# A change to a kernel

A Trainium2 kernel in Tile. Each change is traced through the code before it is run; then its result is given, and at the end why.

## The inputs

From the reference program:

~~~python
D_MODEL = 1024
BATCH = 1
SEQ = 512
DEPTH = 2
GRID_W = 64
CTX_LEN = 256
N_MOD = 9
D_FF = ((8 * D_MODEL // 3 + 127) // 128) * 128
EPS = 1e-6
N_GROUPS = 4
GROUP_W = D_MODEL // N_GROUPS
MIX_W = N_GROUPS * GROUP_W
CONV_K = 31
LN_EPS = 1e-5
LRU_BLOCKS = 4
LRU_CONV_K = 4
LRU_C = 8.0
RWKV_HEAD = 64
RWKV_HEADS = GROUP_W // RWKV_HEAD
DECAY_LORA = 64
AAA_LORA = 64
GATE_LORA = 128
GN_EPS = 64e-5
QK_NOPE = 64
QK_ROPE = 32
V_HEAD = 64
MLA_HEADS = GROUP_W // V_HEAD
Q_LORA = 256
KV_LORA = 128
ROPE_BASE = 10000.0
Q_BLOCK = 128
SM_SCALE = (QK_NOPE + QK_ROPE) ** -0.5
A_COLS = 2 * GROUP_W
B_COLS = 2 * GROUP_W
C_COLS = 3 * GROUP_W + DECAY_LORA + AAA_LORA + GATE_LORA
D_COLS = Q_LORA + KV_LORA + QK_ROPE
IN_COLS = A_COLS + B_COLS + C_COLS + D_COLS
IN_SPLITS = (A_COLS, A_COLS + B_COLS, A_COLS + B_COLS + C_COLS)
RWKV_SPLITS = (GROUP_W, 2 * GROUP_W, 3 * GROUP_W, 3 * GROUP_W + DECAY_LORA,
               3 * GROUP_W + DECAY_LORA + AAA_LORA)
~~~

The reference program's inputs, by name, type and shape:

~~~text
x: float32 [1, 512, 1024]
c: float32 [1, 1024]
ctx: float32 [1, 256, 1024]
c_ctx: float32 [1024]
ada_w: float32 [2, 1024, 9216]
ada_b: float32 [2, 9216]
ffn1_w13: float32 [2, 1024, 5632]
ffn1_w2: float32 [2, 2816, 1024]
ffn2_w13: float32 [2, 1024, 5632]
ffn2_w2: float32 [2, 2816, 1024]
w_in: float32 [2, 1024, 2464]
w_out: float32 [2, 1024, 1024]
cv_dw_w: float32 [2, 31, 256]
cv_dw_b: float32 [2, 256]
cv_ln_g: float32 [2, 256]
cv_ln_b: float32 [2, 256]
lru_conv_w: float32 [2, 4, 256]
lru_conv_b: float32 [2, 256]
lru_wa: float32 [2, 2, 4, 64, 64]
lru_ba: float32 [2, 2, 256]
lru_wx: float32 [2, 2, 4, 64, 64]
lru_bx: float32 [2, 2, 256]
lru_lambda: float32 [2, 2, 256]
rwkv_mu_prev: float32 [2, 1024]
rwkv_mu_next: float32 [2, 1024]
rwkv_w0: float32 [2, 2, 256]
rwkv_w_up: float32 [2, 2, 64, 256]
rwkv_a0: float32 [2, 2, 256]
rwkv_a_up: float32 [2, 2, 64, 256]
rwkv_g_up: float32 [2, 128, 256]
rwkv_k_k: float32 [2, 256]
rwkv_k_a: float32 [2, 256]
rwkv_r_k: float32 [2, 4, 64]
rwkv_gn_g: float32 [2, 256]
rwkv_gn_b: float32 [2, 256]
mla_q_norm: float32 [2, 256]
mla_w_uq: float32 [2, 256, 384]
mla_kv_norm: float32 [2, 128]
mla_w_ukv: float32 [2, 128, 512]
final_norm: float32 [1024]
~~~

## The kernel

This version passes the check below. Parts that the changes do not touch are left out, as marked.

~~~python
import math
from contextlib import ExitStack, contextmanager, nullcontext
from itertools import chain
import concourse.bass as bass
import concourse.tile as tile
from concourse import mybir
from concourse._compat import with_exitstack
F32 = mybir.dt.float32
F32R = mybir.dt.float32r
AF = mybir.ActivationFunctionType
ALU = mybir.AluOpType
PSUM = bass.MemoryType.PSUM
D = 1024
NX = 512
NC = 256
NT = NX + NC
DEPTH = 2
DFF = 2816
EPS = 1e-6
LN_EPS = 1e-5
GN_EPS = 64e-5
SM_SCALE = 96.0 ** -0.5
EH = math.exp(-0.5)
CH = 64
BL = 16
MS = 4 * (BL * 64 + BL)
C_ID = 0
C_MO = 128
C_ML = C_MO + 256
C_I16 = C_ML + 128
C_RS = C_I16 + 256
C_RP = C_RS + 256
C_N = C_RP + 512
PROWS = [
# ... lines 35 to 40 left out
NPR = sum(n for _, n in PROWS)
ARGS = ["cst", "cc", "prm", "x", "ctx", "ada_w", "ffn1_w13", "ffn1_w2", "ffn2_w13", "ffn2_w2", "w_in", "w_rope", "w_out",
# ... lines 43 to 70 left out
def arrange(inp):
    import numpy as np
    a = {"cst": shape_constants()}
    L = DEPTH
# ... lines 75 to 102 left out
def fl(t):
    return t.rearrange("p a t -> p (a t)")
def dhalf(t, h):
    return bass.AP(tensor=t.tensor, offset=t.offset + h * MS, ap=[[64, 64], [2 * MS, 4], [1, 64]])
def ddiag(t):
    return bass.AP(tensor=t.tensor, offset=t.offset, ap=[[MS // 4, 32], [64, BL], [1, BL]])
def upto(g, blocks):
    for end in g:
        blocks -= end
        yield
        if not blocks:
            return
def some(g, n):
    for _ in g:
        for _ in range(n - 1):
            next(g, None)
        yield
def merge(*gens):
    end = object()
    while gens:
        gens = [g for g in gens if next(g, end) is not end]
def seg(t, s):
    return t if s is None else t[:, 128:384] if s == 0 else t.rearrange("p (b t) -> p b t", t=128)[:, 0::3, :]
def like(t, s):
    return t.rearrange("p (b t) -> p b t", t=128) if s == 1 else t
class Unit:
    def __init__(self, **k):
        self.__dict__.update(k)
class Stream:
    def __init__(self, name, n, i):
        self.name, self.n, self.i = name, n, i
        self.x = None
        self.segs = [0, 1] if n == NX else [None]
class Net:
    def __init__(self, ctx, tc, ins, out):
        self.tc, self.nc = tc, tc.nc
        self.ins, self.out = ins, out
        self.n = 0
        self.spl = 4
        self.pool_splits = False
        P = lambda name, bufs=1, **k: ctx.enter_context(tc.tile_pool(name=name, bufs=bufs, **k))
        self.cst = P("cst")
# ... lines 145 to 148 left out
        self.dz = [self.drm.tile([8, MS], F32, name=f"dz{i}") for i in range(6)]
        self.ndz = 0
        self.wide = self.alone = False
        self.held = {}
        self.resc = self.hold("resc", "right")
        self.psg = P("psg", 3, space=PSUM)
        self.wb = self.piece = None
        self.psm = P("psm", 1, space=PSUM)
        self.half = 0
        self.psc = P("psc", 1, space=PSUM)
        self.ps2 = P("ps2", 1, space=PSUM)
        self.sx = Stream("x", NX, 0)
        self.sc = Stream("ctx", NC, 1)
    def nm(self, s):
        self.n += 1
        return f"{s}_{self.n}"
    def hold(self, name, side="left"):
        self.held[name] = self.pool(name, side)
        return self.held[name].__enter__()
    def drop(self, *names):
        for name in names:
            self.held.pop(name).__exit__(None, None, None)
    def weights(self, side="left", raw=3, hi=2, lo=2):
        self.deepw = hi == 4
        self.wbufs = {"raw": raw, "whi": hi, "wlo": lo}
        self.wts = self.hold("wts", side)
    def pG(self):
        return self.psg.tile([128, 512], F32, tag="g", name=self.nm("pg"))
    def pM(self, h=None):
        if self.wide:
            return self.pG()
        if h is None:
            h = self.half = 1 - self.half
        return self.psm.tile([128, 512], F32, tag=f"m{h}", name=self.nm("pm"))
    def pC(self):
        return self.psc.tile([128, 512], F32, tag="c", name=self.nm("pc"))
    def p2(self):
        return self.ps2.tile([128, 1024], F32, tag="t", name=self.nm("pt"))
    def pool(self, name, side="left"):
        return self.tc.tile_pool(name=self.nm(name), bufs=1, side=side, reuse_waits="tile")
    def setup(self):
        nc = self.nc
        self.c = self.cst.tile([128, C_N], F32, name="cst")
        self.ident = self.c[:, C_ID:C_ID + 128]
        def ones(name, v, block=False):
            t = self.cst.tile([128, 128], F32, name=name)
            if block:
                nc.vector.memset(t, 0.0)
                nc.vector.memset(t[0:64, 0:64], v)
                nc.vector.memset(t[64:128, 64:128], v)
            else:
                nc.vector.memset(t, v)
            return t
        self.on = ones("on", 1.0)
        self.bo = ones("bo", 1.0, True)
        def cvec(name, v):
            t = self.cst.tile([128, 1], F32, name=name)
            nc.vector.memset(t, v)
            return t
# ... lines 208 to 210 left out
        self.svf = [self.cst.tile([128, 2, 64], F32, name=f"svf{d}") for d in range(2)]
        self.hfin = self.cst.tile([128, 4], F32, name="hfin")
        self.kTc = self.cst.tile([96, 4, NC], F32, name="kTc")
        self.vtc = self.cst.tile([128, 2, 256], F32, name="vtc")
        with self.pool("ld") as ld:
            cv = ld.tile([128, 16], F32, name="cv")
            nc.sync.dma_start(out=cv, in_=self.ins["cc"])
            nc.sync.dma_start(out=self.ident, in_=self.ins["cst"][:, 0:128])
            th = ld.tile([128, 16], F32, name="cth")
            nc.scalar.activation(out=th, in_=cv, func=AF.Tanh, scale=0.5)
            nc.vector.scalar_tensor_tensor(out=cv, in0=th, scalar=1.0, in1=cv, op0=ALU.add, op1=ALU.mult)
            self.cT = self.cst.tile([128, 8, 32], F32, name="cT")
# ... lines 223 to 225 left out
        self.P, self.M = [], []
    def constants(self):
        nc = self.nc
        nc.sync.dma_start(out=self.c[:, 128:], in_=self.ins["cst"][:, 128:])
        with self.pool("ld") as ld:
            zt = ld.tile([128, MS // 16], F32, name="zero")
            nc.gpsimd.memset(zt, 0.0)
            for t in self.dz:
                nc.sync.dma_start(out=bass.AP(tensor=t.tensor, offset=t.offset, ap=[[MS // 16, 128], [1, MS // 16]]), in_=zt)
    def load(self, S):
        S.xx = (self.res if S.i == 0 else self.resc).tile([128, 8, S.n], F32, name=S.name)
        S.x = [S.xx[:, c, :] for c in range(8)]
        src = self.ins[S.name].rearrange("(c p) n -> p c n", p=128)
        for c in range(0, 8, 2):
            self.nc.sync.dma_start(out=S.xx[:, c:c + 2, :], in_=src[:, c:c + 2, :])
    def params(self, l):
        nc = self.nc
        at = self.par.tile([128, NPR + 80], F32, name=f"pr{l}")
        nc.sync.dma_start(out=at, in_=self.ins["prm"][l])
        pt, bt = at, at[:, NPR:]
        off, o = {}, 0
        for name, n in PROWS:
            off[name] = o
            o += n
        pr = {"bt": bt}
        V = nc.vector
        def g(name, i=0, n=1):
            return pt[:, off[name] + i:off[name] + i + n]
        pr["g"] = g
        d = self.par.tile([128, 64], F32, name=f"der{l}")
        q = 0
        def new(n):
            nonlocal q
            q += n
            return d[:, q - n:q]
        for key, name, n in (("hba", "lru_ba", 4), ("hbx", "lru_bx", 4), ("hw0", "rwkv_w0", 4), ("ha0", "rwkv_a0", 4),
                             ("hka", "rwkv_k_a", 2), ("hlg", "cv_ln_g", 2), ("hlb", "cv_ln_b", 2)):
            pr[key] = new(n)
            V.tensor_scalar(out=pr[key], in0=g(name, 0, n), scalar1=0.5, scalar2=None, op0=ALU.mult)
        pr["c0"] = new(8)
        V.tensor_tensor(out=pr["c0"], in0=g("rwkv_mu_prev", 0, 8), in1=g("rwkv_mu_next", 0, 8), op=ALU.add)
        V.tensor_scalar(out=pr["c0"], in0=pr["c0"], scalar1=-1.0, scalar2=1.0, op0=ALU.mult, op1=ALU.add)
        pr["ka1"] = new(2)
        V.tensor_scalar(out=pr["ka1"], in0=pr["hka"], scalar1=-1.0, scalar2=1.0, op0=ALU.mult, op1=ALU.add)
        lam = g("lru_lambda", 0, 4)
        e, m = new(4), new(4)
        pr["s4"], pr["n4"] = new(4), new(4)
        V.tensor_scalar(out=m, in0=lam, scalar1=-1.0, scalar2=0.0, op0=ALU.mult, op1=ALU.max)
        V.scalar_tensor_tensor(out=e, in0=m, scalar=2.0, in1=lam, op0=ALU.mult, op1=ALU.add)
        nc.scalar.activation(out=e, in_=e, func=AF.Exp, scale=-1.0)
        nc.scalar.activation(out=e, in_=e, func=AF.Ln, bias=1.0)
        V.tensor_tensor(out=e, in0=e, in1=m, op=ALU.add)
        V.tensor_scalar(out=pr["s4"], in0=e, scalar1=4.0, scalar2=None, op0=ALU.mult)
        V.tensor_scalar(out=pr["n4"], in0=e, scalar1=-4.0, scalar2=None, op0=ALU.mult)
        dw = self.par.tile([128, 62], F32, name=f"dw{l}")
        V.tensor_scalar(out=dw, in0=g("cv_dw_w", 0, 62), scalar1=0.5, scalar2=None, op0=ALU.mult)
        pr["dw"] = dw
        self.P.append(pr)
    def ada(self, l):
        nc = self.nc
        mod = self.par.tile([128, 72, 2], F32, name=f"mod{l}")
        sc = self.par.tile([128, 40, 2], F32, name=f"msc{l}")
        sh = lambda i: (lambda c, s: mod[:, i * 8 + c, s:s + 1])
        dv = lambda o: (lambda c, s: sc[:, o + c, s:s + 1])
        self.M.append({"sh": [sh(0), sh(3), sh(6)], "sc": [dv(0), dv(8), dv(16)], "g": [dv(24), sh(5), dv(32)]})
        derived = {1: (0, 1.0, 1.0), 4: (8, 1.0, 1.0), 7: (16, 1.0, 1.0), 2: (24, 0.5, 0.0), 8: (32, 0.5, 0.0)}
        for i0, n in ((0, 2), (2, 1), (3, 2), (5, 1), (6, 2), (8, 1)):
            nj = n * 2
            pa = self.aps()
            for k in range(8):
                for h in range(n):
                    w = self.araw()
                    c0 = (i0 + h) * 1024
                    self.piece = nc.sync.dma_start(out=w, in_=self.ins["ada_w"][l, k * 128:(k + 1) * 128, c0:c0 + 1024]).ins
                    with self.tc.high_priority():
                        for j in range(h * 2, h * 2 + 2):
                            nc.tensor.matmul(pa[j * 32:(j + 1) * 32, :], self.cT[:, k, :], w[:, (j % 2) * 512:(j % 2) * 512 + 512],
                                             start=(k == 0), stop=(k == 7))
                    yield False
            if len(self.P) == l:
                self.params(l)
            row = self.araw()[:, 0:512]
            nc.scalar.copy(out=row[0:nj * 32], in_=pa[0:nj * 32])
            pt = self.aps()
            R = nj * 32
            for i in range(4):
                nc.tensor.transpose(pt[:, i * 128:i * 128 + R], row[0:R, i * 128:(i + 1) * 128], self.ident[0:R, 0:R])
            src = pt.rearrange("p (i j s) -> p i j s", i=4, s=32)
            dst = mod[:, i0 * 8:(i0 + n) * 8, :].rearrange("p (j i) s -> p i j s", i=4)
            b = self.P[l]["bt"][:, i0 * 8:(i0 + n) * 8].rearrange("p (j i) -> p i j", i=4)
            for s in range(2):
                nc.vector.tensor_tensor(out=dst[:, :, :, s], in0=src[:, :, 0:nj, s], in1=b, op=ALU.add)
            for i in range(i0, i0 + n):
                if i in derived:
                    o, a, c = derived[i]
                    nc.vector.tensor_scalar(out=sc[:, o:o + 8, :], in0=mod[:, i * 8:i * 8 + 8, :], scalar1=a, scalar2=c, op0=ALU.mult, op1=ALU.add)
            yield True
    def colsum(self, ones, tiles, N, ps=None):
        ps = self.pM() if ps is None else ps
        for i, t in enumerate(tiles):
            self.nc.tensor.matmul(ps[:, 0:N], ones, t[:, 0:N], start=(i == 0), stop=(i == len(tiles) - 1))
        return ps
    def root(self, r, sums, n, eps):
        if eps is None:
            self.nc.vector.tensor_scalar(out=r, in0=sums, scalar1=1e-24, scalar2=None, op0=ALU.max)
            self.nc.scalar.activation(out=r, in_=r, func=AF.Sqrt)
        else:
            self.nc.scalar.activation(out=r, in_=sums, func=AF.Sqrt, scale=1.0 / n, bias=eps)
        self.nc.vector.reciprocal(out=r, in_=r)
    def rstd(self, tiles, N, groups, n, eps, tag="r", h=None):
        nc = self.nc
        nb, G = N // 128, groups
        ones = self.on if G == 1 else self.bo
        ps = self.pM(h)
        sums = ps[:, 0:nb * G]
# ... lines 341 to 343 left out
        r = self.small.tile([128, 8], F32, tag=tag, name=self.nm("r"), bufs=2)[:, 0:nb * G]
# ... lines 345 to 350 left out
    def meansq(self, pool, S, s, bank=None):
        nc, N = self.nc, NC
        T = lambda tag, bufs=1: pool.tile([128, N], F32, tag=tag, name=self.nm(tag), bufs=bufs)
        sqs, accs = [], [T("nacc", 3) for _ in range(2)]
# ... lines 355 to 366 left out
    def norm(self, pool, hs, l, i, S, bank=None):
        nc = self.nc
        M, st = self.M[l], S.i
        for s in S.segs:
            rs = self.meansq(pool, S, s, bank)
            for c in range(8):
                t = like(pool.tile([128, NC], F32, tag="nt", name=self.nm("nt"), bufs=2), s)
                hi, lo = [seg(hs[c][:, q, :], s) for q in range(2)]
                nc.vector.scalar_tensor_tensor(out=t, in0=seg(S.x[c], s), scalar=M["sc"][i](c, st), in1=like(rs, s), op0=ALU.mult, op1=ALU.mult)
                nc.scalar.activation(out=hi, in_=t, func=AF.Identity, bias=M["sh"][i](c, st))
                nc.vector.scalar_tensor_tensor(out=lo, in0=t, scalar=M["sh"][i](c, st), in1=hi.bitcast(F32), op0=ALU.add, op1=ALU.subtract)
            yield
    def htiles(self, pool, S):
        return [pool.tile([128, 2, S.n], F32R, tag="h", name=self.nm("h"), bufs=8) for _ in range(8)]
    def loadw(self, src, new=None):
        _, nk, ncol = src.shape
        raw = (new or self.wtile)("raw", F32)
        self.nc.sync.dma_start(out=raw[:, 0:nk * ncol].rearrange("p (k c) -> p k c", k=nk), in_=src)
        return self.splitw(raw, nk, ncol, new)
    def wtile(self, tag, dt):
        return self.wts.tile([128, 1024], dt, tag=tag, name=self.nm(tag), bufs=self.wbufs[tag])
    def rawtile(self):
        return self.wtile("raw", F32)
    def splitw(self, raw, nk, ncol, new=None):
        nc = self.nc
        hi, lo = [(new or self.wtile)(t, F32R) for t in ("whi", "wlo")]
        n = nk * ncol
        nc.scalar.copy(out=hi[:, 0:n], in_=raw[:, 0:n])
        self.spl += 1
        eng = nc.gpsimd if self.spl % 3 == 0 or self.pool_splits else nc.vector
        with self.tc.high_priority():
            eng.tensor_tensor(out=lo[:, 0:n], in0=raw[:, 0:n], in1=hi[:, 0:n].bitcast(F32), op=ALU.subtract)
        return hi[:, 0:n].rearrange("p (k c) -> p k c", k=nk), lo[:, 0:n].rearrange("p (k c) -> p k c", k=nk)
    def gemm(self, W, c0, m, hs, N, ps=None, s=None, first=True, last=True):
        ps = self.pG() if ps is None else ps
        nk = len(hs)
        todo = [(0, k, q) for k in range(nk) for q in range(2)] + [(1, k, 0) for k in range(nk)]
        for i, (w, k, q) in enumerate(todo):
            self.nc.tensor.matmul(seg(ps[0:m, 0:N], s), W[w][:, k, c0:c0 + m], seg(hs[k][:, q, 0:N], s), start=(first and i == 0), stop=(last and i == len(todo) - 1))
        return ps
    def gemms(self, Ws, hs, S):
        out = [self.pG() if i < 2 else self.pM() for i in range(len(Ws))]
        for s in S.segs:
            for W, ps in zip(Ws, out):
                self.gemm(W, 0, 128, hs, S.n, ps, s)
        return out
    def split(self, dst, src, N):
        nc = self.nc
        nc.scalar.copy(out=dst[:, 0, 0:N], in_=src[:, 0:N])
        nc.vector.tensor_tensor(out=dst[:, 1, 0:N], in0=src[:, 0:N], in1=dst[:, 0, 0:N].bitcast(F32), op=ALU.subtract)
    def addx(self, S, m, ps, gate, s=None):
        x = seg(S.x[m], s)
        with self.tc.high_priority():
            self.nc.vector.scalar_tensor_tensor(out=x, in0=seg(ps[:, 0:S.n], s), scalar=gate(m, S.i), in1=x, op0=ALU.mult, op1=ALU.add)
    @contextmanager
    def hidden(self, S, side="left"):
        with self.pool("fh", side) as hp, self.pool("fw", side) as fp:
            yield Unit(hp=hp, fp=fp, hs=self.htiles(hp, S))
    def ffn(self, *a):
        for _ in self.ffn_groups(*a):
            pass
    def ffn_groups(self, l, w13, w2, i, S, f, between=None, after=iter(())):
        nc, N = self.nc, S.n
        w13, w2 = self.ins[w13][l], self.ins[w2][l]
        j0, ready = 0, []
        for nj in (4, 4, 4, 4, 4, 2) if S.i else (2, 2, 4, 4, 4, 4, 2) if l == 0 and i == 0 else (2, 4, 4, 4, 4, 4):
            hid = []
            for j in range(j0, j0 + nj):
                with self.tc.issue_after(self.piece) if l == 0 and i == 0 and S.i == 0 and j in (1, 2) else nullcontext():
                    Ws = [self.loadw(w13[o + i]) for i in range(j, j + (2 if j == 0 and self.deepw else 1)) for o in (0, DFF // 128)] if not ready else []
                ready = ready or (self.gemms(Ws, f.hs, S) if j == 0 else [self.gemm(W, 0, 128, f.hs, N) for W in Ws])
                pg, pu = ready.pop(0), ready.pop(0)
                with self.tc.high_priority():
                    t = f.fp.tile([128, N], F32, tag="ft", name=self.nm("ft"), bufs=2)
                    nc.scalar.activation(out=t, in_=pg[:, 0:N], func=AF.Tanh, scale=0.5)
                    nc.vector.scalar_tensor_tensor(out=t, in0=t, scalar=1.0, in1=pg[:, 0:N], op0=ALU.add, op1=ALU.mult)
                    nc.vector.scalar_tensor_tensor(out=t, in0=pu[:, 0:N], scalar=0.5, in1=t, op0=ALU.mult, op1=ALU.mult)
                    hd = f.fp.tile([128, 2, N], F32R, tag="hid", name=self.nm("hid"), bufs=4)
                    self.split(hd, t, N)
                hid.append(hd)
                if between is not None:
                    next(between, None)
            gate = self.M[l]["g"][i]
            for s in S.segs if j0 + nj == DFF // 128 else [None]:
                for mb in range(4):
                    W = self.loadw(w2[mb][:, j0:j0 + nj, :])
                    for m in range(2):
                        self.addx(S, mb * 2 + m, self.gemm(W, m * 128, 128, hid, N, None, s), gate, s)
                if j0 + nj == DFF // 128:
                    next(after, None)
            j0 += nj
            yield
    def frame(self, S, a):
        N = S.n
        cp = self.hold("mc", a)
        self.rkv = [cp.tile([128, 2, N], F32, name=self.nm("rkv")) for _ in range(4)]
        self.wa = cp.tile([128, N], F32, name=self.nm("wa"))
        self.sg = cp.tile([128, N], F32, name=self.nm("sg"))
        ap = self.hold("abd", a)
        self.z = [ap.tile([128, N + 30], F32, name=self.nm("z")) for _ in range(2)]
        self.xv = [ap.tile([128, N], F32, name=self.nm("xv")) for _ in range(2)]
        self.gb = [ap.tile([128, N], F32, name=self.nm("gb")) for _ in range(2)]
        self.cq = [ap.tile([128, N], F32, name=self.nm("cq")) for _ in range(2)]
        self.ckv = ap.tile([128, N], F32, name=self.nm("ckv"))
        self.kr = ap.tile([32, N], F32, name=self.nm("kr"))
        self.ac = [ap.tile([128, N], F32, name=self.nm("ac")) for _ in range(2)]
    def mix(self, l, S, out, f=None, hs=None):
        pr = self.P[l]
        N = S.n
        wide = f is not None
        a, b = ("left", "right") if wide else ("right", "left")
        if hs is None:
            self.frame(S, a)
        if wide:
            with self.pool("wk", a) as wp:
                self.winproj_c(l, S, f.hs, wp, out, pr)
                self.winproj(l, S, f.hs, wp, out, pr)
            self.taps(S, pr)
            self.drop("wts", "fh", "resc")
            with self.pool("rw", b) as wp:
                self.wb = self.pG()
                rw = self.rwkv(l, S, wp, out, pr, 4)
                self.wide = self.alone = True
                ro = self.rwkv_out(l, S, wp, pr, rw)
                with ExitStack() as keep:
                    self.others(l, S, out, pr, a, keep, ro)
                    self.drop("abd")
                    self.wide = False
                    f.hs = self.htiles(self.hold("fh", a), S)
                    f.wn = self.hold("wn", a)
                    for _ in ro:
                        pass
                self.alone, self.wb = False, None
            return
        side = a if S.i else b
        if hs is None:
            hs = self.htiles(self.hold("wh", side), S)
            with self.pool("wn", side) as wp:
                for _ in self.norm(wp, hs, l, 1, S, self.pM):
                    pass
        with self.pool("wk", side) as wp:
            self.winproj_c(l, S, hs, wp, out, pr)
            self.winproj(l, S, hs, wp, out, pr)
        self.drop("wh")
        if out:
            self.taps(S, pr)
        with ExitStack() as keep:
            self.others(l, S, out, pr, a, keep)
        self.drop("abd")
        with self.pool("rw", a) as wp:
            rw = self.rwkv(l, S, wp, out, pr, 3 if S.i else 4)
            if out:
                for _ in self.rwkv_out(l, S, wp, pr, rw):
                    pass
        self.drop("mc")
    def others(self, l, S, out, pr, side, keep, first=iter(())):
        if self.wide:
            ap, bank = self.hold("aw", side), self.pG()
            self.araw = lambda: ap.tile([128, 1024], F32, tag="aw", name=self.nm("aw"), bufs=3)
            self.aps = lambda: bank
            for _ in self.rest:
                pass
        with self.pool("yo", side) as yp:
            with ExitStack() as pools:
                mp = pools.enter_context(self.pool("mla", side))
                m = self.mla(l, S, mp, yp, out, pr)
                if self.wide:
                    for _ in m:
                        pass
                    m = iter(())
                    pools.pop_all().close()
                with self.pool("lru", side) as wp:
                    r = self.lru(l, S, wp, out, pr)
                    if self.wide:
                        merge(chain(m, r))
                    else:
                        merge(m, r)
            if not out:
                return
            op = keep.enter_context(self.pool("ow", "left" if side == "right" else "right"))
            bufs = {"raw": 2, "whi": 3, "wlo": 3} if self.wide else {"raw": 3, "whi": 5, "wlo": 5}
            self.ow = lambda tag, dt: op.tile([128, 512], dt, tag=tag, name=self.nm(tag), bufs=bufs[tag])
            self.conv(l, S, pr)
            with self.pool("y2", side) as yp:
                parts = [(3, self.my)]
                for grp, ts in ((1, self.gb), (0, self.ac)):
                    ys = []
                    for t in ts:
                        yt = self.ysplit(S, yp, 4)
                        self.split(yt, t, S.n)
                        ys.append(yt)
                    parts.append((grp, ys))
                wide, self.wide = self.wide, False
                next(first, None)
                self.wide = wide
                self.wout(l, parts, S)
        if "aw" in self.held:
            self.drop("aw")
    def ysplit(self, S, pool, bufs):
        return pool.tile([128, 2, S.n], F32R, tag="ys", name=self.nm("ys"), bufs=bufs)
    def wout(self, l, parts, S, s=None):
        w, end = self.ins["w_out"][l], len(parts) - 1
        for mb in range(4):
            Ws = [self.loadw(w[grp][mb], self.ow) for grp, _ in parts]
            ps = [self.pG(), self.pG()] if self.alone else self.p2().rearrange("p (i n) -> p i n", i=2)
            for i in range(2):
                o = ps[i] if self.alone else ps[:, i, :]
                for n, (W, (_, ys)) in enumerate(zip(Ws, parts)):
                    self.gemm(W, i * 128, 128, ys, S.n, o, s, n == 0, n == end)
                self.addx(S, mb * 2 + i, o, self.M[l]["g"][1], s)
    def projector(self, l, S, hs, wp, nw=5, nr=2):
        w_in = self.ins["w_in"][l]
        return (lambda c0: self.gemm(self.loadw(w_in[c0 // 128]), 0, 128, hs, S.n),
                lambda name: wp.tile([128, S.n + 3], F32, tag="ww", name=self.nm(name), bufs=nw),
                lambda name: wp.tile([128, S.n], F32, tag="wr", name=self.nm(name), bufs=nr))
    def winproj_c(self, l, S, hs, wp, out, pr):
        nc, V, N = self.nc, self.nc.vector, S.n
        g = pr["g"]
        self.pool_splits = S.i == 0
        proj, W_, R_ = self.projector(l, S, hs, wp)
        w_in = self.ins["w_in"][l]
        first = self.gemms([self.loadw(w_in[8 + c]) for c in range(4 if self.deepw else 2)], hs, S) if len(S.segs) > 1 else []
        for c in range(8):
            if not out and c in (0, 1, 7):
                continue
            ps = first.pop(0) if first else proj(1024 + c * 128)
            up = W_("up")
            V.memset(up[:, 0:1], 0.0)
            V.memset(up[:, N + 1:N + 2], 0.0)
            nc.scalar.copy(out=up[:, 1:N + 1], in_=ps[:, 0:N])
            sh = W_("sh")
            nc.scalar.activation(out=sh[:, 0:N], in_=ps[:, 0:N], func=AF.Identity, scale=pr["c0"][:, c:c + 1])
            V.scalar_tensor_tensor(out=sh[:, 0:N], in0=up[:, 0:N], scalar=g("rwkv_mu_prev", c), in1=sh[:, 0:N], op0=ALU.mult, op1=ALU.add)
            dst = self.rkv[c // 2][:, c % 2, :] if c < 6 else (self.wa if c == 6 else self.sg)
            V.scalar_tensor_tensor(out=dst, in0=up[:, 2:N + 2], scalar=g("rwkv_mu_next", c), in1=sh[:, 0:N], op0=ALU.mult, op1=ALU.add)
            if c == 6:
                nc.scalar.activation(out=dst[0:64], in_=dst[0:64], func=AF.Tanh)
            if c == 7:
                nc.scalar.activation(out=dst, in_=dst, func=AF.Tanh, scale=0.5)
                V.tensor_scalar(out=dst, in0=dst, scalar1=0.5, scalar2=0.5, op0=ALU.mult, op1=ALU.add)
        k, kk = self.rkv[1], self.rkv[3]
        for p in range(2):
            V.tensor_scalar(out=kk[:, p, :], in0=k[:, p, :], scalar1=g("rwkv_k_k", p), scalar2=None, op0=ALU.mult)
            sq = R_("ksq")
            nc.scalar.activation(out=sq, in_=kk[:, p, :], func=AF.Square)
            self.root(sq, self.colsum(self.bo, [sq], N)[:, 0:N], 1, None)
            V.tensor_tensor(out=kk[:, p, :], in0=kk[:, p, :], in1=sq, op=ALU.mult)
        self.pool_splits = False
    def winproj(self, l, S, hs, wp, out, pr, nw=5, nr=2):
        nc, V, N = self.nc, self.nc.vector, S.n
# ... lines 617 to 680 left out
    def rotcols(self, w):
        nc = self.nc
        for o in (0, 16):
            nc.vector.tensor_scalar(out=w[:, :, 32 + o:40 + o], in0=w[:, :, o + 8:o + 16], scalar1=-1.0, scalar2=None, op0=ALU.mult)
            nc.vector.tensor_copy(out=w[:, :, 40 + o:48 + o], in_=w[:, :, o:o + 8])
    def taps(self, S, pr):
        V, N = self.nc.vector, S.n
        for j in range(31):
            for c in range(2):
                z, ac = self.z[c][:, j:j + N], self.ac[c]
                w = pr["dw"][:, j * 2 + c:j * 2 + c + 1]
                if j == 0:
                    V.tensor_scalar(out=ac, in0=z, scalar1=w, scalar2=pr["g"]("cv_dw_b", c), op0=ALU.mult, op1=ALU.add)
                else:
                    V.scalar_tensor_tensor(out=ac, in0=z, scalar=w, in1=ac, op0=ALU.mult, op1=ALU.add)
    def conv(self, l, S, pr):
        nc, V, N = self.nc, self.nc.vector, S.n
        ds, sqs = self.ac, []
        ps = self.colsum(self.on, ds, N)
        for c, ac in enumerate(ds):
# ... lines 701 to 711 left out
    def lru(self, l, S, wp, out, pr):
        nc, V, N = self.nc, self.nc.vector, S.n
        W = wp.tile([128, 8, 128], F32, name=self.nm("lw"))
        nc.sync.dma_start(out=W, in_=self.ins["lru_w"][l])
        T = lambda tag: wp.tile([128, N], F32, tag=tag, name=self.nm(tag), bufs=2)
# ... lines 717 to 746 left out
    def mla(self, l, S, wp, yp, out, pr):
        nc, V, N = self.nc, self.nc.vector, S.n
# ... lines 749 to 752 left out
        wkv = wp.tile([128, 4, 2, 64], F32, name=self.nm("wkv"))
        nc.sync.dma_start(out=wkv, in_=self.ins["ukv_w"][l])
        if out:
            wuq = wp.tile([128, 8, 128], F32, name=self.nm("wuq"))
            nc.sync.dma_start(out=wuq[:, :, 0:96], in_=self.ins["uq_w"][l].rearrange("p k h c -> p (k h) c"))
            self.rotcols(wuq[:, :, 64:128])
        vt = wp.tile([128, 4, 256], F32, name=self.nm("vt")) if isx else self.vtc
# ... lines 760 to 766 left out
        for h0 in (0, 2):
            kTs, qTs = [], []
            for h in (h0, h0 + 1):
                kT = wp.tile([96, N], F32, tag="kT", name=self.nm("kT"), bufs=2) if isx else self.kTc[:, h, :]
# ... lines 771 to 778 left out
                qT = wp.tile([96, N], F32, tag="qT", name=self.nm("qT"), bufs=2)
# ... lines 780 to 782 left out
                if isx:
                    nc.scalar.copy(out=qT[0:64], in_=ps[0:64, 0:N])
                    t1 = wp.tile([128, nk * 128], F32, tag="p", name=self.nm("r1"), bufs=2)[:, 0:N]
# ... lines 786 to 795 left out
            for qb in range(nb):
                pts = []
                for h, kT, qT in zip((h0, h0 + 1), kTs, qTs):
                    pt = wp.tile([128, nk, 128], F32, tag="pt", name=self.nm("pt"), bufs=2)
# ... lines 800 to 804 left out
                    st = wp.tile([128, 4], F32, tag="st", name=self.nm("st"), bufs=4)
                    p = wp.tile([128, n], F32, tag="p", name=self.nm("p"), bufs=2)
# ... lines 807 to 828 left out
    def rwkv(self, l, S, wp, out, pr, deep):
        nc, V, ins, N = self.nc, self.nc.vector, self.ins, S.n
        g = pr["g"]
        r, k, v, kk = self.rkv
        wau = wp.tile([128, 2, 2, 256], F32, name=self.nm("wau"))
        nc.sync.dma_start(out=wau, in_=ins["up_w"][l])
        yt = bs = None
        if out:
            yt, bs = [wp.tile([128, 2, N], F32, name=self.nm(t)) for t in ("yt", "bs")]
        nch = N // CH
        self.nu, self.nch, self.lta = deep, nch, [None, None]
        self.batch = S.i == 0 and self.wb is None
        us, seen = [], set()
        for b0 in range(0, nch, 2):
            for d in range(2):
                b = b0 if d == 0 else nch - 2 - b0
                us.append(Unit(i=len(us), S=S, wp=wp, pr=pr, wau=wau, bs=bs, yt=yt, out=out, d=d, b=b, fresh=b not in seen,
                               first=b0 == 0, last=b0 == nch - 2))
                seen.add(b)
        stages = [(self.rw_elem,)] + ([(self.rw_sub, self.rw_lev)] if deep == 3 else [(self.rw_sub,), (self.rw_lev,)]) + [(self.rw_chain,)]
        n, m = len(us), len(stages)
        for i in range(n + m - 1):
            merge(*[self.urgent(chain(*[f(us[i - j]) for f in stages[j]]), j) for j in range(m - 1, -1, -1) if 0 <= i - j < n])
        return yt, bs
    def urgent(self, g, j):
        while True:
            with self.tc.high_priority(100 * j):
                try:
                    next(g)
                except StopIteration:
                    return
            yield
    def rwkv_out(self, l, S, wp, pr, rw):
        nc, V, ins, N = self.nc, self.nc.vector, self.ins, S.n
        g = pr["g"]
        v = self.rkv[2]
        yt, bs = rw
        n = NC
        full = {"raw": ["lq0", "lq1"], "whi": ["bk0", "bk1"], "wlo": ["lq2", "bk2"]} if self.nu == 3 else \
            {"raw": ["lq0", "lq1", "lq2"], "whi": ["bk0", "bk1", "lq3"], "wlo": ["bk2", "wr2", "bk3"]}
        gup = wp.tile([128, 256], F32, name=self.nm("gup"))
        nc.sync.dma_start(out=gup, in_=ins["g_up"][l])
        yo = [wp.tile([128, 2, N], F32R, tag=f"wr{p}", name=self.nm("ys"), bufs=1) for p in range(2)]
        for s in S.segs:
            ring = {"raw": ["lq0"], "whi": ["lq1", "bk0"], "wlo": ["bk1"]} if s == 0 else full
            def ow(tag, dt):
                ring[tag].append(ring[tag].pop(0))
                return wp.tile([128, 512], dt, tag=ring[tag][-1], name=self.nm(tag), bufs=1)
            of = lambda t: like(t[:, 0:n if s is not None else N], s)
            def sums(w, t):
                ps = self.pM(s)
                nc.tensor.matmul(of(ps), w, t, start=True, stop=True)
                return of(ps)
            for p in range(2):
                y, b = seg(yt[:, p, :], s), seg(bs[:, p, :], s)
                sq = wp.tile([128, n if s is not None else N], F32, tag="e3" if s is not None or N == n else f"wr{self.nu - 1}", name=self.nm("gsq"), bufs=1)
                V.scalar_tensor_tensor(out=y, in0=sums(self.bo, y), scalar=-1.0 / 64, in1=y, op0=ALU.mult, op1=ALU.add)
                nc.scalar.activation(out=of(sq), in_=y, func=AF.Square)
                rs = self.rstd([sq], n if s is not None else N, 2, 64, self.vgn, "rg%s" % s, s)
                V.scalar_tensor_tensor(out=y, in0=y, scalar=g("rwkv_gn_g", p), in1=of(rs), op0=ALU.mult, op1=ALU.mult)
                V.tensor_tensor(out=b, in0=sums(self.bo, b), in1=seg(v[:, p, :], s), op=ALU.mult)
                V.scalar_tensor_tensor(out=y, in0=y, scalar=g("rwkv_gn_b", p), in1=b, op0=ALU.add, op1=ALU.add)
                V.tensor_tensor(out=y, in0=y, in1=sums(gup[:, p * 128:(p + 1) * 128], seg(self.sg, s)), op=ALU.mult)
                hi, lo = [seg(yo[p][:, q, :], s) for q in range(2)]
                nc.scalar.copy(out=hi, in_=y)
                V.tensor_tensor(out=lo, in0=y, in1=hi.bitcast(F32), op=ALU.subtract)
            yield
            if not self.alone:
                self.ow = ow
            self.wout(l, [(2, yo)], S, s)
    def slot(self, u, shape, tag, bufs):
        return u.wp.tile(shape, F32, tag=f"{tag}{u.i % bufs}", name=self.nm(tag), bufs=1)
    def rw_elem(self, u):
# ... lines 902 to 904 left out
        r, k, v, kk = self.rkv
        N = 2 * CH
        S = slice(b * CH, b * CH + N)
        T = lambda tag: wp.tile([128, 2, N], F32, tag=tag, name=self.nm(tag), bufs=2 if self.wb is not None and tag in ("lw", "ta") else 1)
        U = lambda tag, bufs: self.slot(u, [128, 4, 128], tag, bufs)
# ... lines 910 to 928 left out
        cs, e3 = T("cs"), T("e3")
# ... lines 930 to 943 left out
        u.pc = wp.tile([128, 4], F32, tag="pc", name=self.nm("pc"), bufs=self.nu)
# ... lines 945 to 950 left out
        for h in range(2):
            R = slice(h * 64, h * 64 + 64)
# ... lines 953 to 964 left out
        for p in range(2):
# ... lines 966 to 970 left out
            Q = slice(p * 2, p * 2 + 2)
            H = [slice(h * 64, h * 64 + 64) for h in range(2)]
            for rows in (0, 1):
                for h in range(2):
                    R = H[h if rows == 0 else 1 - h]
                    V.tensor_tensor(out=lq[R, Q] if rows == 0 else wr[R, Q, 0:ny, H[h]], in0=pv[R, :, 0:ny, H[h]],
                                    in1=mo[R, 0:ny].unsqueeze(1).to_broadcast([64, 2, ny, 64]), op=ALU.mult)
                if rows == 0 and p == 1:
                    u.d1 = self.drm.tile([8, MS], F32, tag="lt", name=self.nm("dl"), bufs=3)
# ... lines 980 to 1001 left out
    def gates(self, u, half):
        nc, d, pr, n = self.nc, u.d, u.pr, 4 * CH
        t = self.lta[d] = u.wp.tile([128, 2, 2, n], F32, tag=f"lta{d}", name=self.nm("lta"), bufs=1)
        for q, bias in enumerate(("hw0", "ha0")):
            ps = self.pM(0)
            for p in range(2):
                nc.tensor.matmul(ps[:, p * n:(p + 1) * n], u.wau[:, d, q, p * 128:(p + 1) * 128], self.wa[:, half * n:(half + 1) * n], start=True, stop=True)
            for p in range(2):
                nc.scalar.activation(out=t[:, q, p, :], in_=ps[:, p * n:(p + 1) * n], func=AF.Tanh, scale=0.5, bias=pr[bias][:, d * 2 + p:d * 2 + p + 1])
    def rw_sub(self, u):
        nc, V = self.nc, self.nc.vector
        wp, d = u.wp, u.d
        z = wp.tile([32, BL, BL], F32, tag="bz", name=self.nm("bz"), bufs=1)
        t = wp.tile([32, 64], F32, tag="bt", name=self.nm("bt"), bufs=1)
        nc.gpsimd.tensor_tensor(out=z, in0=self.c[0:32, C_I16:C_I16 + 256].rearrange("p (i j) -> p i j", i=BL), in1=u.u, op=ALU.subtract)
        for k in (range(BL - 2, 0, -1) if d == 0 else range(1, BL - 1)):
            I, J = (slice(0, k), slice(k + 1, BL)) if d == 0 else (slice(k + 1, BL), slice(0, k))
# ... lines 1019 to 1026 left out
        zt = wp.tile([32, BL, BL], F32, tag="zt", name=self.nm("zt"), bufs=1)
# ... lines 1028 to 1035 left out
    def rw_lev(self, u):
# ... lines 1037 to 1045 left out
        for h in range(2):
            R = slice((1 - h) * 64, (1 - h) * 64 + 64)
# ... lines 1048 to 1050 left out
        x, e = u.x, wp.tile([128, 4, 64], F32, tag="ee", name=self.nm("ee"), bufs=1)
        L = u.lq[:, :, 0, :]
        QH = [(q, slice(h * 64, h * 64 + 64)) for q in range(4) for h in range(2)]
        def each(f):
            ps = self.pM(1)[:, 0:256].rearrange("p (q t) -> p q t", q=4)
            for q, H in QH:
                f(ps[H, q, :], q, H)
            return ps
# ... lines 1059 to 1065 left out
        A, B = (slice(0, 32), slice(32, 64)) if d == 0 else (slice(32, 64), slice(0, 32))
        PA, PB = [[slice(h * 64 + t.start, h * 64 + t.stop) for h in range(2)] for t in (A, B)]
        for I, O, a, b, s, t in ((PA, PB, L, x, B, A), (PB, PA, e, xt, A, B)):
# ... lines 1069 to 1078 left out
    def rw_chain(self, u):
# ... lines 1080 to 1082 left out
        HS = [slice(h * 64, h * 64 + 64) for h in range(2)]
# ... lines 1084 to 1090 left out
        for c in order:
# ... lines 1092 to 1097 left out
            w = wp.tile([128, 128], F32, tag="w", name=self.nm("w"), bufs=1)
# ... lines 1099 to 1109 left out
            PH = [(p, H) for p in range(2) for H in HS]
# ... lines 1111 to 1127 left out
    def finish(self, pool, f):
        nc, S = self.nc, self.sx
        bt = self.P[0]["bt"]
        for s in S.segs:
            rs = self.meansq(f.fp, S, s)
            for c in range(8):
                t = like(pool.tile([128, NC], F32, tag="fo", name=self.nm("fo"), bufs=8), s)
                nc.vector.scalar_tensor_tensor(out=t, in0=seg(S.x[c], s), scalar=bt[:, 72 + c:73 + c], in1=like(rs, s), op0=ALU.mult, op1=ALU.mult)
                nc.sync.dma_start(out=seg(self.out[c * 128:(c + 1) * 128, :], s), in_=t)
            yield
    def run(self):
        sx, sc = self.sx, self.sc
        done = lambda g: [None for _ in g]
        self.setup()
        with self.hidden(sx) as f:
            self.weights("left", 4, 3, 3)
            with self.pool("aw", "right") as ap:
                self.araw = lambda: ap.tile([128, 1024], F32, tag="aw", name=self.nm("aw"), bufs=8)
                self.aps = self.pM
                a0 = self.ada(0)
                for i in range(8):
                    next(a0)
                self.load(sx)
                next(x for x in a0 if x)
                done(self.norm(f.fp, f.hs, 0, 0, sx))
                todo = some(upto(a0, 1), 5)
                def feed():
                    while True:
                        next(todo, None)
                        yield
                hx = Unit()
                def after():
                    yield from self.norm(f.fp, hx.hs, 0, 1, sx)
                ff = self.ffn_groups(0, "ffn1_w13", "ffn1_w2", 0, sx, f, feed(), after())
                next(ff)
                done(todo)
                with self.tc.issue_after(self.piece):
                    self.load(sc)
                def early():
                    yield from some(upto(a0, 2), 2)
                    with self.tc.issue_after(self.piece):
                        self.params(1)
                with self.hidden(sc) as fc:
                    todo = early()
                    done(self.norm(fc.fp, fc.hs, 0, 0, sc))
                    self.ffn(0, "ffn1_w13", "ffn1_w2", 0, sc, fc, feed())
                done(todo)
                with self.tc.issue_after(self.piece):
                    self.constants()
            self.drop("wts")
            self.weights()
            self.araw, self.aps = self.rawtile, self.pG
            a1 = self.ada(1)
            late = todo = some(chain(a0, upto(a1, 2)), 4)
            next(ff)
            self.mix(0, sc, True)
            self.frame(sx, "right")
            hx.hs = self.htiles(self.hold("wh", "right"), sx)
            done(chain(ff, late))
            self.drop("wts")
        self.weights()
        with self.hidden(sc) as f:
            late = upto(a1, 1)
            ff = chain(self.norm(f.fp, f.hs, 0, 2, sc), self.ffn_groups(0, "ffn2_w13", "ffn2_w2", 2, sc, f, late))
            self.mix(0, sx, True, None, hx.hs)
            hp = self.hold("fh", "right")
            fx = Unit(hs=self.htiles(hp, sx))
            with self.pool("wn", "right") as wp:
                done(self.norm(wp, fx.hs, 0, 2, sx, self.pM))
            done(chain(ff, late))
            f.hs = self.htiles(f.hp, sc)
            done(self.norm(f.fp, f.hs, 1, 0, sc))
            self.ffn(1, "ffn1_w13", "ffn1_w2", 0, sc, f)
        f = fx
        with self.pool("fw") as f.fp:
            hs = self.htiles(hp, sx)
            ff = self.ffn_groups(0, "ffn2_w13", "ffn2_w2", 2, sx, f, some(upto(a1, 1), 2), self.norm(f.fp, hs, 1, 0, sx))
            next(ff)
            self.mix(1, sc, False)
            done(ff)
        self.drop("wts")
        self.weights("right", 4, 4, 4)
        with self.pool("fw") as f.fp:
            f.hs, hs = hs, self.htiles(hp, sx)
            self.ffn(1, "ffn1_w13", "ffn1_w2", 0, sx, f, None, self.norm(f.fp, hs, 1, 1, sx))
        f.hs, self.rest = hs, a1
        self.mix(1, sx, True, f)
        done(self.norm(f.wn, f.hs, 1, 2, sx, self.p2))
        self.weights("left", 4, 4, 4)
        with self.pool("fw") as f.fp, self.pool("fin") as fin:
            self.ffn(1, "ffn2_w13", "ffn2_w2", 2, sx, f, None, self.finish(fin, f))
        self.drop("wts", "wn", "fh", "mc")
@with_exitstack
def net_kernel(ctx, tc, *args):
    Net(ctx, tc, dict(zip(ARGS, args[:-1])), args[-1]).run()
def kernel(**inputs):
    import numpy as _np
    import concourse.bacc as _bacc
    import concourse.tile as _tile
    from concourse import mybir as _mybir
    from concourse.bass_utils import run_bass_kernel_spmd as _run
    nc = _bacc.Bacc("TRN2", target_bir_lowering=False, num_devices=1)
    arrays, args = {}, []
    for name, a in arrange(inputs).items():
        arrays[f"in_{name}_dram"] = a
        args.append(nc.dram_tensor(f"in_{name}_dram", a.shape, _mybir.dt.from_np(a.dtype), kind="ExternalInput").ap())
    args.append(nc.dram_tensor("out_0_dram", (D, NX), F32, kind="ExternalOutput").ap())
# ... lines 1235 to 1239 left out
~~~

## The check

Each version is built for the chip and then run in the instruction-level simulator with its race detector on. The run must end, and the outputs must be finite and agree with the reference within bounds. A version can fail by a data race, a semaphore race, a deadlock, NaN or inf, wrong values, a read of memory that it has not written, or a refusal by the build. The simulator fills memory that was never written with NaN and refuses most reads of bytes that still belong to an earlier tile. Tile gives a tile its slot at its first write; tiles of one tag take their slots in the order in which the code first writes them, while other ready work may be reordered; a deadlock over slots is found when the kernel is built.

## Change 1, to the kernel above

~~~diff
--- before.py
+++ after.py
@@ -149,6 +149,7 @@
         self.dz = [self.drm.tile([8, MS], F32, name=f"dz{i}") for i in range(6)]
         self.ndz = 0
         self.wide = self.alone = False
+        self.aacc = None
         self.held = {}
         self.resc = self.hold("resc", "right")
         self.psg = P("psg", 3, space=PSUM)
@@ -168,6 +169,8 @@
     def drop(self, *names):
         for name in names:
             self.held.pop(name).__exit__(None, None, None)
+    def sums(self, pool):
+        self.aacc = lambda s: pool.tile([128, 512], F32, tag=f"aa{s}", name=self.nm("aa"))
     def weights(self, side="left", raw=3, hi=2, lo=2):
         self.deepw = hi == 4
         self.wbufs = {"raw": raw, "whi": hi, "wlo": lo}
@@ -290,6 +293,16 @@
         self.M.append({"sh": [sh(0), sh(3), sh(6)], "sc": [dv(0), dv(8), dv(16)], "g": [dv(24), sh(5), dv(32)]})
         derived = {1: (0, 1.0, 1.0), 4: (8, 1.0, 1.0), 7: (16, 1.0, 1.0), 2: (24, 0.5, 0.0), 8: (32, 0.5, 0.0)}
         for i0, n in ((0, 2), (2, 1), (3, 2), (5, 1), (6, 2), (8, 1)):
+            if self.aacc:
+                if len(self.P) == l:
+                    self.params(l)
+                for i in range(i0, i0 + n):
+                    yield from self.ada_sums(l, i, mod)
+                    if i in derived:
+                        o, a, c = derived[i]
+                        nc.vector.tensor_scalar(out=sc[:, o:o + 8, :], in0=mod[:, i * 8:i * 8 + 8, :], scalar1=a, scalar2=c, op0=ALU.mult, op1=ALU.add)
+                yield True
+                continue
             nj = n * 2
             pa = self.aps()
             for k in range(8):
@@ -320,6 +333,34 @@
                     o, a, c = derived[i]
                     nc.vector.tensor_scalar(out=sc[:, o:o + 8, :], in0=mod[:, i * 8:i * 8 + 8, :], scalar1=a, scalar2=c, op0=ALU.mult, op1=ALU.add)
             yield True
+    def ada_sums(self, l, i, mod):
+        nc = self.nc
+        both = l == 0 or i < 5
+        engs = (nc.vector, nc.gpsimd)[0:1 + both]
+        for h in range(2):
+            acc = [self.aacc(s) for s in range(len(engs))]
+            c0 = i * 1024 + h * 512
+            for kk in range(4):
+                w = self.araw().rearrange("p (k c) -> p k c", k=2)
+                self.piece = nc.sync.dma_start(out=w, in_=self.ins["ada_w"][l, kk * 256:(kk + 1) * 256, c0:c0 + 512].rearrange("(k p) c -> p k c", p=128)).ins
+                for k in range(2):
+                    for s, eng in enumerate(engs):
+                        cs = self.cT[:, kk * 2 + k, s:s + 1]
+                        if kk + k == 0:
+                            eng.tensor_scalar(out=acc[s], in0=w[:, k], scalar1=cs, scalar2=None, op0=ALU.mult)
+                        else:
+                            eng.scalar_tensor_tensor(out=acc[s], in0=w[:, k], scalar=cs, in1=acc[s], op0=ALU.mult, op1=ALU.add)
+                yield False
+            pt = self.aps()[:, 0:8].rearrange("p (j s) -> p j s", s=2)
+            todo = [(j, s) for s in range(len(engs)) for j in range(4)]
+            with self.tc.high_priority():
+                for j, s in todo:
+                    nc.tensor.matmul(pt[:, j, s:s + 1], acc[s][:, j * 128:(j + 1) * 128], self.on[:, 0:1], start=(j + s == 0), stop=((j, s) == todo[-1]))
+                f = slice(i * 8 + h * 4, i * 8 + h * 4 + 4)
+                n = len(engs)
+                nc.vector.tensor_tensor(out=mod[:, f, 0:n], in0=pt[:, :, 0:n], in1=self.P[l]["bt"][:, f].unsqueeze(2).to_broadcast([128, 4, n]), op=ALU.add)
+        if not both:
+            nc.vector.memset(mod[:, i * 8:i * 8 + 8, 1], 0.0)
     def colsum(self, ones, tiles, N, ps=None):
         ps = self.pM() if ps is None else ps
         for i, t in enumerate(tiles):
@@ -469,7 +510,9 @@
         self.cq = [ap.tile([128, N], F32, name=self.nm("cq")) for _ in range(2)]
         self.ckv = ap.tile([128, N], F32, name=self.nm("ckv"))
         self.kr = ap.tile([32, N], F32, name=self.nm("kr"))
-        self.ac = [ap.tile([128, N], F32, name=self.nm("ac")) for _ in range(2)]
+    def accs(self, S, side):
+        p = self.hold("acp", side)
+        self.ac = [p.tile([128, S.n], F32, name=self.nm("ac")) for _ in range(2)]
     def mix(self, l, S, out, f=None, hs=None):
         pr = self.P[l]
         N = S.n
@@ -481,6 +524,7 @@
             with self.pool("wk", a) as wp:
                 self.winproj_c(l, S, f.hs, wp, out, pr)
                 self.winproj(l, S, f.hs, wp, out, pr)
+            self.accs(S, a)
             self.taps(S, pr)
             self.drop("wts", "fh", "resc")
             with self.pool("rw", b) as wp:
@@ -490,7 +534,7 @@
                 ro = self.rwkv_out(l, S, wp, pr, rw)
                 with ExitStack() as keep:
                     self.others(l, S, out, pr, a, keep, ro)
-                    self.drop("abd")
+                    self.drop("acp", "abd")
                     self.wide = False
                     f.hs = self.htiles(self.hold("fh", a), S)
                     f.wn = self.hold("wn", a)
@@ -509,10 +553,11 @@
             self.winproj(l, S, hs, wp, out, pr)
         self.drop("wh")
         if out:
+            self.accs(S, a)
             self.taps(S, pr)
         with ExitStack() as keep:
             self.others(l, S, out, pr, a, keep)
-        self.drop("abd")
+        self.drop(*["acp"] * out, "abd")
         with self.pool("rw", a) as wp:
             rw = self.rwkv(l, S, wp, out, pr, 3 if S.i else 4)
             if out:
@@ -524,6 +569,7 @@
             ap, bank = self.hold("aw", side), self.pG()
             self.araw = lambda: ap.tile([128, 1024], F32, tag="aw", name=self.nm("aw"), bufs=3)
             self.aps = lambda: bank
+            self.aacc = None
             for _ in self.rest:
                 pass
         with self.pool("yo", side) as yp:
@@ -560,8 +606,6 @@
                 next(first, None)
                 self.wide = wide
                 self.wout(l, parts, S)
-        if "aw" in self.held:
-            self.drop("aw")
     def ysplit(self, S, pool, bufs):
         return pool.tile([128, 2, S.n], F32R, tag="ys", name=self.nm("ys"), bufs=bufs)
     def wout(self, l, parts, S, s=None):
@@ -1142,13 +1186,14 @@
         with self.hidden(sx) as f:
             self.weights("left", 4, 3, 3)
             with self.pool("aw", "right") as ap:
-                self.araw = lambda: ap.tile([128, 1024], F32, tag="aw", name=self.nm("aw"), bufs=8)
+                self.araw = lambda: ap.tile([128, 1024], F32, tag="aw", name=self.nm("aw"), bufs=7)
                 self.aps = self.pM
                 a0 = self.ada(0)
                 for i in range(8):
                     next(a0)
                 self.load(sx)
                 next(x for x in a0 if x)
+                self.sums(ap)
                 done(self.norm(f.fp, f.hs, 0, 0, sx))
                 todo = some(upto(a0, 1), 5)
                 def feed():
@@ -1177,6 +1222,7 @@
             self.drop("wts")
             self.weights()
             self.araw, self.aps = self.rawtile, self.pG
+            self.sums(self.wts)
             a1 = self.ada(1)
             late = todo = some(chain(a0, upto(a1, 2)), 4)
             next(ff)
@@ -1186,6 +1232,7 @@
             done(chain(ff, late))
             self.drop("wts")
         self.weights()
+        self.aacc = None
         with self.hidden(sc) as f:
             late = upto(a1, 1)
             ff = chain(self.norm(f.fp, f.hs, 0, 2, sc), self.ffn_groups(0, "ffn2_w13", "ffn2_w2", 2, sc, f, late))
@@ -1201,6 +1248,7 @@
         f = fx
         with self.pool("fw") as f.fp:
             hs = self.htiles(hp, sx)
+            self.sums(f.fp)
             ff = self.ffn_groups(0, "ffn2_w13", "ffn2_w2", 2, sx, f, some(upto(a1, 1), 2), self.norm(f.fp, hs, 1, 0, sx))
             next(ff)
             self.mix(1, sc, False)
~~~

### Trace

1. Hunks in order.
 - `__init__`: `self.aacc = None`.
 - `sums(pool)`: sets a closure giving `[128, 512]` F32 tiles, tags `aa0`/`aa1`, one slot each.
 - `ada`: a new branch when `self.aacc` is set.
 - `ada_sums`: weighted sums on the vector and gpsimd engines, one-column matmuls into `self.aps()`, an add into `mod`.
 - `frame`/`accs`: `self.ac` moves from pool `abd` to a new held pool `acp`.
 - `mix`: `accs` before `taps`, and `acp` added to the two drops.
 - `others`: `self.aacc = None` in the wide branch; at the end, `if "aw" in self.held: self.drop("aw")` is deleted.
 - `run`: `bufs=8` becomes `bufs=7`; `sums(ap)`, `sums(self.wts)`, `self.aacc = None` and `sums(f.fp)` are added.

2. Which groups of `ada` take the new path? The first group of `a0` starts while `aacc` is None, and it is drained by `next(x for x in a0 if x)` before `self.sums(ap)`. Group (2,1) comes through `upto(a0, 1)`, and (3,2), (5,1) through `early`, all with pool `ap`. Groups (6,2), (8,1) of `a0` and (0,2), (2,1) of `a1` run with `self.wts`, and `done(chain(ff, late))` finishes them before `self.drop("wts")`. Group (3,2) of `a1` uses the old path after `self.aacc = None`, (5,1) uses `f.fp`, and the rest runs in `others` after its own `self.aacc = None`. Each generator stops at a `True`, so no accumulator outlives its pool.

3. Is an accumulator written before it is read? At `kk=0, k=0` the test `kk + k == 0` holds and `tensor_scalar` writes all 512 columns. At `kk=0, k=1` the sum is 1 and `acc` is read and rewritten; at `kk=1, k=0` it is 1 again; the last trip is `kk=3, k=1`, sum 4. Rows of `cT` go through `kk * 2 + k` = 0..7, matching DMA rows `(k p)` from `kk * 256`. The write comes first, under the same name.

4. Operands: `w[:, k]` is `[128, 512]`, `cs` is `[128, 1]`, and all are F32 in SBUF, so gpsimd touches no PSUM. The DMA puts 128 partitions outermost with 512-element runs. `cT`'s writer is partly left out in `setup`, but the old path uses the same first two columns, through transposed rows `s` 0 and 1.

5. PSUM: `start=(j + s == 0)` is true only for the first matmul. With `len(engs) == 2`, eight matmuls write columns `2j+s`. The Trainium skill's PSUM page says the first flag clears the bank's bits over the written quadrants, and later writes where the bit is clear overwrite. Each output has 128 rows, so all four quadrants are cleared at once, and every column is written once. Thus no column adds to old data. The stationary slice holds 128 columns and `self.on[:, 0:1]` is ones, so the product is the sum over partitions.

6. With `l == 1, i >= 5`, `both` is false: only stream 0 is written, `pt[:, :, 0:1]` is read, and `memset` fills `mod[..., 1]` before the derived `tensor_scalar` can read it. Does anything need the real stream 1? `mix(1, sc, False)` returns from `others` before `wout`, and layer 1 has no second feed-forward for `sc`. Its norm needs `i` 3 and 4, which the old path made for both streams. The zeros are not used.

7. Slot waits: `aa0` has one slot; the next half's first write waits for the previous half's four matmuls, already traced earlier in the code. In the `f.fp` phase, `next(ff)` consumes two steps of two, so a half is finished before `mix(1, sc, False)`, and the remaining ones do not need a later release. No cycle follows. The `ap` pool loses 4096 bytes by `bufs=7` and gains 2 x 2048.

8. Does `acp` respect the two sides? In `mix(0, sc, True)`, `abd` is on the right, `wh` above it is dropped, then `acp` is opened on the right; `others` closes its pools and `drop("acp", "abd")` follows from the top. `mix(0, sx, ...)` has `wh` on the right likewise. With `out` false the list `["acp"] * out` is empty. `self.ac` is first written by `taps` at `j == 0`; whether the left-out part of `winproj` names it cannot be seen.

9. Now the wide call `mix(1, sx, True, f)`: `a = "left"`. The left side holds `mc`, `abd`, then `wk` closed, then `acp`. `others` does `ap, bank = self.hold("aw", side)`, with `side = "left"`, so `aw` sits on top of `acp`: three slots of 4096 bytes, 12288 bytes per partition. `yo`, `mla`, `lru`, `y2` open above it; `mla` is closed by `pools.pop_all().close()`, the others by their `with`. `ow` is on the right.

10. What closes `aw`? The deleted two lines were the only ones naming it for `drop`. `hold` enters the pool by hand and `held` keeps it, so no `with` exits it. After `others` the left side is therefore `mc`, `abd`, `acp`, `aw`.

11. The next line is `self.drop("acp", "abd")`. It exits `acp` and then `abd` while `aw`, opened later on the same side, is still open. Is out-of-order release used anywhere else? `drop("wts", "fh", "resc")` goes from the top on the right; the last `drop("wts", "wn", "fh", "mc")` goes from the top on the left except for `mc`, which lies under the still open `aw`; the others nest. Pools with a `side` behave here as a stack from each end, and this is the first release from under an open pool.

12. Consequences: a builder that holds the sides as stacks refuses the exit of `acp` beneath `aw`. If it tolerated that, `aw` would still stay open to the end, its 12 KiB with it, as `fh`, `wn`, `wts`, `fw` and `fin` are opened; that total cannot be formed with parts left out. The final drops never name `aw` either, so the pool is unclosed when the kernel ends. The Trainium skill does not say how the pools are checked.

13. Weighing: the new arithmetic, PSUM flags, stream-1 zeros and slot order close. The unreleased `aw` pool under `self.drop("acp", "abd")` is met on every schedule, during tracing, before anything runs. The forecast is a refusal by the build over pool release order or space; the remaining doubt is whether the builder tolerates that order.

Verdict before the run: the build refuses it (chance of passing: 14 in 100).

### Result

The version was refused by the build.

~~~text
ValueError: I-492: Engine Pool is invalid for TensorScalarPtr instruction. Must be DVE. A scalar_tensor_tensor runs only on the Vector engine (DVE), and the compiler refuses the program. Use nc.vector.scalar_tensor_tensor
  line 116, in some: for _ in g:
  line 110, in upto: for end in g:
  line 300, in ada: yield from self.ada_sums(l, i, mod)
  line 352, in ada_sums: eng.scalar_tensor_tensor(out=acc[s], in0=w[:, k], scalar=cs, in1=acc[s], op0=ALU.mult, op1=ALU.add)
~~~

## Trying a fix

The build refuses a `scalar_tensor_tensor` on engine Pool, at line 352 in `ada_sums`. `engs` holds `nc.vector` and `nc.gpsimd` while `both` is true. At `kk=0, k=0` both engines take `tensor_scalar`, and no refusal came there; at `kk=0, k=1` the `else` line gives gpsimd the instruction that only the Vector engine runs. That added line set it off. A repair can keep the gpsimd sum with accepted forms: the product by `tensor_scalar`, then a `tensor_tensor` add. Writing the product back into `w[:, k]` needs no new tile, because the vector sum reads that slice earlier in code order and nothing reads it afterwards. The message hides step 11's fault, `aw` still open when `self.drop("acp", "abd")` runs, so the patch lets that drop name `aw` first.

~~~diff
--- before.py
+++ after.py
@@ -349,6 +349,9 @@
                         if kk + k == 0:
                             eng.tensor_scalar(out=acc[s], in0=w[:, k], scalar1=cs, scalar2=None, op0=ALU.mult)
+                        elif s == 0:
+                            eng.scalar_tensor_tensor(out=acc[s], in0=w[:, k], scalar=cs, in1=acc[s], op0=ALU.mult, op1=ALU.add)
                         else:
-                            eng.scalar_tensor_tensor(out=acc[s], in0=w[:, k], scalar=cs, in1=acc[s], op0=ALU.mult, op1=ALU.add)
+                            eng.tensor_scalar(out=w[:, k], in0=w[:, k], scalar1=cs, scalar2=None, op0=ALU.mult)
+                            eng.tensor_tensor(out=acc[s], in0=w[:, k], in1=acc[s], op=ALU.add)
                 yield False
             pt = self.aps()[:, 0:8].rearrange("p (j s) -> p j s", s=2)
@@ -535,5 +538,5 @@
                 with ExitStack() as keep:
                     self.others(l, S, out, pr, a, keep, ro)
-                    self.drop("acp", "abd")
+                    self.drop("aw", "acp", "abd")
                     self.wide = False
                     f.hs = self.htiles(self.hold("fh", a), S)
~~~

Gpsimd now gets only `tensor_scalar` and `tensor_tensor`, and Tile orders its overwrite of `w[:, k]` after the vector read. No tile is added by the patch, and `aw`, `acp`, `abd` close from the top. The change itself puts 4096 bytes into `wts`, while `ac`, also 4096 bytes for 512 columns, has left `abd` in that phase. The main risks are a space limit elsewhere, a left-out use of `self.ac`, and a slot wait over `aa0` or `aa1`. Chance of passing: 72 in 100.

The patched version passed the check.

The pass confirms the engine cause; the patched version was not run on a chip. The patch cures the fault for the check and keeps both accumulators, giving up the fused gpsimd step: each later term takes two gpsimd instructions and holds `w` through them. The `aw` hunk was not tested alone, so "The message hides step 11's fault" is unproven. No other printed line calls `scalar_tensor_tensor` on gpsimd.

## Why change 1 failed

The deciding rule comes from the build's message: an engine must be able to run the instruction it is handed, whatever the operands and their memory. Before the change, every printed `scalar_tensor_tensor` was called on the vector engine, and in the printed lines gpsimd was given only `memset` and `tensor_tensor`. The tuple `engs`, looped over with one method name, removed that separation.

On a chip. The build refuses this version, so no program exists and nothing reaches a chip.

The trace in hindsight. The forecast of a refusal was right, its cause wrong: steps 9 to 13 decided it on the unreleased `aw` pool, not on the engine. Step 4 checked dtype, shape and memory, but not whether gpsimd may run `scalar_tensor_tensor`. Step 13's claim that the new arithmetic closes is false: that call is refused. Step 7's "a half is finished" is false: two calls of two steps are four yields, stopping at kk=3's `yield False`, before the four matmuls. Steps 11 and 12 guess at how the builder treats pool order; the build stopped earlier, and the patched version drops `aw` first, so no run settles that doubt.

To carry over. When a change picks the engine from a tuple and calls the same method on each, check every method against every engine it can reach, branch by branch; here `tensor_scalar` on gpsimd drew no refusal, while `scalar_tensor_tensor` did.
